# Moving the high-part rounding of the projection weights from the Pool engine to the Scalar engine in both mixer phases

A Trainium2 kernel in raw Bass, reviewed for correctness before it was run.

## The reference

~~~python
import jax, jax.numpy as jnp
from jax import lax
import numpy as np
D_MODEL = 1024
BATCH = 1
SEQ = 1024
DEPTH = 2
HEAD_DIM = 64
ROPE_THETA = 10000.0
RMS_EPS = 1e-6
MIX_HALF = D_MODEL // 2
A_HEADS = MIX_HALF // HEAD_DIM
A_KV_HEADS = 2
IDX_HEADS = 8
IDX_DIM = 64
DSA_TOPK = 256
Q_BLOCK = 128
B_HEAD_DIM = 128
B_HEADS = MIX_HALF // B_HEAD_DIM
B_CHUNK = 64
C_WIDTH = MIX_HALF
C_BLOCKS = 8
C_BLOCK_W = C_WIDTH // C_BLOCKS
CONV_WIDTH = 4
RG_C = 8.0
D_HEADS = MIX_HALF // HEAD_DIM
D_KV_HEADS = 2
WINDOW = 128
MLP_HIDDEN = 4 * D_MODEL
N_EVEN = (DEPTH + 1) // 2
N_ODD = DEPTH // 2
EVEN_SPLITS = (A_HEADS * HEAD_DIM, A_KV_HEADS * HEAD_DIM, A_KV_HEADS * HEAD_DIM,
               IDX_HEADS * IDX_DIM, IDX_DIM, IDX_HEADS,
               MIX_HALF, MIX_HALF, MIX_HALF, MIX_HALF)
ODD_SPLITS = (C_WIDTH, C_WIDTH, D_HEADS * HEAD_DIM, D_KV_HEADS * HEAD_DIM, D_KV_HEADS * HEAD_DIM)
kernel_name = 'hybrid_dsa_hgrn2_rglru_swa_trunk'
def rms_norm(x, g):
    xf = x.astype(jnp.float32)
    y = xf * lax.rsqrt(jnp.mean(xf * xf, axis=-1, keepdims=True) + RMS_EPS)
    return (y * g.astype(jnp.float32)).astype(x.dtype)
def split_cols(z, sizes):
    cuts = [int(c) for c in np.cumsum(sizes)[:-1]]
    return jnp.split(z, cuts, axis=-1)
def rope_tables(positions, dim):
    inv_freq = 1.0 / (ROPE_THETA ** (jnp.arange(0, dim, 2, dtype=jnp.float32) / dim))
    ang = positions.astype(jnp.float32)[..., None] * inv_freq
    return jnp.cos(ang)[:, :, None, :], jnp.sin(ang)[:, :, None, :]
def apply_rope(x, cos, sin):
    xf = x.astype(jnp.float32)
    x1, x2 = jnp.split(xf, 2, axis=-1)
    return jnp.concatenate([x1 * cos - x2 * sin, x2 * cos + x1 * sin], axis=-1).astype(x.dtype)
def dsa_attention(q, k, v, iq, ik, iw):
    b, s, h, dh = q.shape
    hkv = k.shape[2]
    grp = h // hkv
    topk = min(DSA_TOPK, s // 4)
    nblk = s // Q_BLOCK
    key_pos = jnp.arange(s)
    def blocks(a):
        return a.reshape(b, nblk, Q_BLOCK, *a.shape[2:]).swapaxes(0, 1)
    def block_fn(args):
        qb, iqb, iwb, qpos = args
        sc = jnp.einsum('bqhd,bsd->bqhs', iqb, ik).astype(jnp.float32)
        score = jnp.einsum('bqhs,bqh->bqs', jax.nn.relu(sc) * IDX_DIM ** -0.5,
                           iwb.astype(jnp.float32) * IDX_HEADS ** -0.5)
        causal = key_pos[None, :] <= qpos[:, None]
        score = jnp.where(causal[None], score, -jnp.inf)
        _, sel = lax.top_k(score, topk)
        valid = sel <= qpos[None, :, None]
        ksel = jax.vmap(lambda kb, ib: kb[ib])(k, sel)
        vsel = jax.vmap(lambda vb, ib: vb[ib])(v, sel)
        qg = qb.reshape(b, Q_BLOCK, hkv, grp, dh)
        logits = jnp.einsum('bqgrd,bqkgd->bqgrk', qg, ksel).astype(jnp.float32) * dh ** -0.5
        logits = jnp.where(valid[:, :, None, None, :], logits, -jnp.inf)
        p = jax.nn.softmax(logits, axis=-1)
        o = jnp.einsum('bqgrk,bqkgd->bqgrd', p.astype(vsel.dtype), vsel)
        return o.reshape(b, Q_BLOCK, h * dh)
    qpos_blocks = jnp.arange(s).reshape(nblk, Q_BLOCK)
    out = lax.map(block_fn, (blocks(q), blocks(iq), blocks(iw), qpos_blocks))
    return out.swapaxes(0, 1).reshape(b, s, h * dh)
def hgrn2(q, f_logit, i, lb):
    b, s, _ = q.shape
    nc = s // B_CHUNK
    qf = jax.nn.silu(q.astype(jnp.float32))
    f = lb + (1.0 - lb) * jax.nn.sigmoid(f_logit.astype(jnp.float32))
    kf = 1.0 - f
    logf = jnp.log(f)
    def chunks(a):
        return a.astype(jnp.float32).reshape(b, nc, B_CHUNK, B_HEADS, B_HEAD_DIM).transpose(1, 0, 3, 2, 4)
    qc, kc, vc = chunks(qf), chunks(kf), chunks(i)
    bc = jnp.cumsum(chunks(logf), axis=3)
    tri = jnp.tril(jnp.ones((B_CHUNK, B_CHUNK), dtype=bool))
    def step(state, xs):
        qt, kt, vt, bt = xs
        rel = jnp.where(tri[None, None, :, :, None],
                        bt[:, :, :, None, :] - bt[:, :, None, :, :], -jnp.inf)
        att = jnp.einsum('bhtd,bhsd,bhtsd->bhts', qt, kt, jnp.exp(rel))
        o = jnp.einsum('bhts,bhsv->bhtv', att, vt) + \
            jnp.einsum('bhtd,bhdv->bhtv', qt * jnp.exp(bt), state)
        b_last = bt[:, :, -1:, :]
        new_state = jnp.exp(b_last[:, :, 0, :])[..., None] * state + \
            jnp.einsum('bhsd,bhsv->bhdv', kt * jnp.exp(b_last - bt), vt)
        return new_state, o
    state0 = jnp.zeros((b, B_HEADS, B_HEAD_DIM, B_HEAD_DIM), jnp.float32)
    _, o = lax.scan(step, state0, (qc, kc, vc, bc))
    return o.transpose(1, 0, 3, 2, 4).reshape(b, s, B_HEADS, B_HEAD_DIM)
def causal_depthwise_conv(x, w, bias):
    y = lax.conv_general_dilated(x, w[:, None, :].astype(x.dtype), window_strides=(1,),
                                 padding=[(CONV_WIDTH - 1, 0)],
                                 dimension_numbers=('NWC', 'WIO', 'NWC'),
                                 feature_group_count=x.shape[-1])
    return y + bias.astype(x.dtype)
def rg_lru(x, wr, br, wi, bi, lam):
    b, s, c = x.shape
    xf = x.astype(jnp.float32)
    xb = xf.reshape(b, s, C_BLOCKS, C_BLOCK_W)
    r = jax.nn.sigmoid(jnp.einsum('bsnc,ncd->bsnd', xb, wr.astype(jnp.float32)).reshape(b, s, c)
                       + br.astype(jnp.float32))
    ig = jax.nn.sigmoid(jnp.einsum('bsnc,ncd->bsnd', xb, wi.astype(jnp.float32)).reshape(b, s, c)
                        + bi.astype(jnp.float32))
    log_a = -RG_C * r * jax.nn.softplus(-lam.astype(jnp.float32))
    a = jnp.exp(log_a)
    u = jnp.sqrt(-jnp.expm1(2.0 * log_a)) * (ig * xf)
    def combine(left, right):
        a1, b1 = left
        a2, b2 = right
        return a1 * a2, a2 * b1 + b2
    _, h = lax.associative_scan(combine, (a, u), axis=1)
    return h.astype(x.dtype)
def swa_with_sinks(q, k, v, sinks):
    b, s, h, dh = q.shape
    hkv = k.shape[2]
    grp = h // hkv
    nb = s // WINDOW
    qb = q.reshape(b, nb, WINDOW, hkv, grp, dh)
    def with_prev(a):
        ab = a.reshape(b, nb, WINDOW, hkv, dh)
        prev = jnp.concatenate([jnp.zeros_like(ab[:, :1]), ab[:, :-1]], axis=1)
        return jnp.concatenate([prev, ab], axis=2)
    kk, vv = with_prev(k), with_prev(v)
    logits = jnp.einsum('bnqgrd,bnkgd->bngrqk', qb, kk).astype(jnp.float32) * dh ** -0.5
    qi = jnp.arange(WINDOW)[:, None]
    kj = jnp.arange(2 * WINDOW)[None, :]
    diff = WINDOW + qi - kj
    band = (diff >= 0) & (diff < WINDOW)
    key_abs = jnp.arange(nb)[:, None, None] * WINDOW + kj[None] - WINDOW
    mask = band[None] & (key_abs >= 0)
    logits = jnp.where(mask[None, :, None, None], logits, -jnp.inf)
    sink = sinks.astype(jnp.float32).reshape(hkv, grp)[None, None, :, :, None, None]
    m = jnp.maximum(jnp.max(logits, axis=-1, keepdims=True), sink)
    p = jnp.exp(logits - m)
    p = p / (jnp.sum(p, axis=-1, keepdims=True) + jnp.exp(sink - m))
    o = jnp.einsum('bngrqk,bnkgd->bnqgrd', p.astype(vv.dtype), vv)
    return o.reshape(b, s, h * dh)
def setup_inputs(seed: int = 0) -> dict:
    key = jax.random.key(seed)
    ks = jax.random.split(key, 26)
    f32 = jnp.float32
    def nrm(k, shape, scale):
        return jax.random.normal(k, shape, f32) * scale
    x = jax.random.normal(ks[0], (BATCH, SEQ, D_MODEL), f32)
    offsets = jax.random.randint(ks[1], (BATCH, 1), 0, 2048, dtype=jnp.int32)
    positions = offsets + jnp.arange(SEQ, dtype=jnp.int32)[None, :]
    lam_target = jax.random.uniform(ks[17], (N_ODD, C_WIDTH), f32, minval=0.9, maxval=0.999)
    lam_base = lam_target ** (1.0 / RG_C)
    return {
        'x': x,
        'positions': positions,
        'norm_mix_g': 1.0 + nrm(ks[2], (DEPTH, D_MODEL), 0.05),
        'norm_mlp_g': 1.0 + nrm(ks[3], (DEPTH, D_MODEL), 0.05),
        'even_w_in': nrm(ks[4], (N_EVEN, D_MODEL, sum(EVEN_SPLITS)), D_MODEL ** -0.5),
        'even_w_out': nrm(ks[5], (N_EVEN, D_MODEL, D_MODEL), D_MODEL ** -0.5),
        'a_q_norm_g': 1.0 + nrm(ks[6], (N_EVEN, HEAD_DIM), 0.05),
        'a_k_norm_g': 1.0 + nrm(ks[7], (N_EVEN, HEAD_DIM), 0.05),
        'b_lb_logits': nrm(ks[8], (N_EVEN + 1, MIX_HALF), 0.5),
        'b_out_norm_g': 1.0 + nrm(ks[9], (N_EVEN, B_HEAD_DIM), 0.05),
        'odd_w_in': nrm(ks[10], (N_ODD, D_MODEL, sum(ODD_SPLITS)), D_MODEL ** -0.5),
        'odd_w_out': nrm(ks[11], (N_ODD, D_MODEL, D_MODEL), D_MODEL ** -0.5),
        'c_conv_w': nrm(ks[12], (N_ODD, CONV_WIDTH, C_WIDTH), CONV_WIDTH ** -0.5),
        'c_conv_b': nrm(ks[13], (N_ODD, C_WIDTH), 0.01),
        'c_rgate_w': nrm(ks[14], (N_ODD, C_BLOCKS, C_BLOCK_W, C_BLOCK_W), C_BLOCK_W ** -0.5),
        'c_rgate_b': nrm(ks[15], (N_ODD, C_WIDTH), 0.01),
        'c_igate_w': nrm(ks[16], (N_ODD, C_BLOCKS, C_BLOCK_W, C_BLOCK_W), C_BLOCK_W ** -0.5),
        'c_igate_b': nrm(ks[18], (N_ODD, C_WIDTH), 0.01),
        'c_lambda': jnp.log(lam_base) - jnp.log1p(-lam_base),
        'd_q_norm_g': 1.0 + nrm(ks[19], (N_ODD, HEAD_DIM), 0.05),
        'd_k_norm_g': 1.0 + nrm(ks[20], (N_ODD, HEAD_DIM), 0.05),
        'd_sinks': nrm(ks[21], (N_ODD, D_HEADS), 0.5),
        'mlp_w_up': nrm(ks[22], (DEPTH, D_MODEL, MLP_HIDDEN), D_MODEL ** -0.5),
        'mlp_w_down': nrm(ks[23], (DEPTH, MLP_HIDDEN, D_MODEL), MLP_HIDDEN ** -0.5),
    }
def reference(x, positions, norm_mix_g, norm_mlp_g, even_w_in, even_w_out, a_q_norm_g, a_k_norm_g,
              b_lb_logits, b_out_norm_g, odd_w_in, odd_w_out, c_conv_w, c_conv_b, c_rgate_w, c_rgate_b,
              c_igate_w, c_igate_b, c_lambda, d_q_norm_g, d_k_norm_g, d_sinks, mlp_w_up, mlp_w_down):
    b, s, _ = x.shape
    cos, sin = rope_tables(positions, HEAD_DIM)
    cos_i, sin_i = rope_tables(positions, IDX_DIM)
    lb_all = jnp.cumsum(jax.nn.softmax(b_lb_logits.astype(jnp.float32), axis=0), axis=0)
    for layer in range(DEPTH):
        h = rms_norm(x, norm_mix_g[layer])
        if layer % 2 == 0:
            j = layer // 2
            z = h @ even_w_in[j]
            aq, ak, av, iq, ik, iw, bq, bf, bi, bg = split_cols(z, EVEN_SPLITS)
            aq = apply_rope(rms_norm(aq.reshape(b, s, A_HEADS, HEAD_DIM), a_q_norm_g[j]), cos, sin)
            ak = apply_rope(rms_norm(ak.reshape(b, s, A_KV_HEADS, HEAD_DIM), a_k_norm_g[j]), cos, sin)
            av = av.reshape(b, s, A_KV_HEADS, HEAD_DIM)
            iq = apply_rope(iq.reshape(b, s, IDX_HEADS, IDX_DIM), cos_i, sin_i)
            ik = apply_rope(ik[:, :, None, :], cos_i, sin_i)[:, :, 0, :]
            o_a = dsa_attention(aq, ak, av, iq, ik, iw)
            o_b = rms_norm(hgrn2(bq, bf, bi, lb_all[j]), b_out_norm_g[j]).reshape(b, s, MIX_HALF)
            o_b = (o_b * jax.nn.silu(bg.astype(jnp.float32))).astype(x.dtype)
            mix = jnp.concatenate([o_a.astype(x.dtype), o_b], axis=-1) @ even_w_out[j]
        else:
            j = layer // 2
            z = h @ odd_w_in[j]
            cg, cx, dq, dk, dv = split_cols(z, ODD_SPLITS)
            xc = causal_depthwise_conv(cx, c_conv_w[j], c_conv_b[j])
            o_c = jax.nn.gelu(cg) * rg_lru(xc, c_rgate_w[j], c_rgate_b[j], c_igate_w[j], c_igate_b[j], c_lambda[j])
            dq = apply_rope(rms_norm(dq.reshape(b, s, D_HEADS, HEAD_DIM), d_q_norm_g[j]), cos, sin)
            dk = apply_rope(rms_norm(dk.reshape(b, s, D_KV_HEADS, HEAD_DIM), d_k_norm_g[j]), cos, sin)
            dv = dv.reshape(b, s, D_KV_HEADS, HEAD_DIM)
            o_d = swa_with_sinks(dq, dk, dv, d_sinks[j])
            mix = jnp.concatenate([o_c.astype(x.dtype), o_d.astype(x.dtype)], axis=-1) @ odd_w_out[j]
        x = x + mix
        h = rms_norm(x, norm_mlp_g[layer])
        x = x + jnp.square(jax.nn.relu(h @ mlp_w_up[layer])) @ mlp_w_down[layer]
    return x
_drawn_inputs = setup_inputs
def setup_inputs(seed=0):
    import zlib
    import numpy as np
    out = dict(_drawn_inputs(seed))
    spreads = {}
    factors = {'a_q_norm_g': 8.0,
     'a_k_norm_g': 8.0,
     'c_conv_b': 4.077,
     'c_rgate_b': 64.0,
     'c_igate_b': 43.707,
     'd_q_norm_g': 8.0,
     'd_k_norm_g': 8.0,
     'd_sinks': 64.0}
    for name, (base, spread) in spreads.items():
        noise = np.random.default_rng([zlib.crc32(name.encode()), seed]).standard_normal(out[name].shape)
        drawn = base * np.exp(spread * noise) if base else spread * noise
        out[name] = __import__('jax').numpy.asarray(drawn.astype(out[name].dtype))
    for name, factor in factors.items():
        out[name] = (out[name] * factor).astype(out[name].dtype)
    return out
~~~

## The kernel before

This version passed the check below.

Parts that the change does not touch are left out, as marked.

~~~python
from contextlib import ExitStack
import math
import numpy as np
import concourse.bass as bass
from concourse import mybir
ALU = mybir.AluOpType
ACT = mybir.ActivationFunctionType
AX_X = mybir.AxisListType.X
F32 = mybir.dt.float32
F32R = mybir.dt.float32r
BF16 = mybir.dt.bfloat16
F16 = mybir.dt.float16
I32 = mybir.dt.int32
I8 = mybir.dt.int8
I16 = mybir.dt.int16
U16 = mybir.dt.uint16
P = 128
S = 1024
D = 1024
T = S // P
KC = D // P
HT = S // 2
HID = 4 * D
HD = 64
NH = 8
TOPK = 256
EPS = 1e-6
BIG = 1e30
MLP_GROUP = 4
MLP_ITERS = HID // P // MLP_GROUP
S_UNITS, S_SUMS, S_ITERS = 4 + 7, 4 * 7, MLP_ITERS - 1
MLP_UNITS, MLP_SUMS = S_UNITS * S_ITERS + 8, S_SUMS * S_ITERS + 16
A_Q, A_K, A_V = 0, 512, 640
I_Q, I_K = 768, 1280
B_Q, B_F, B_I, B_G = 1352, 1864, 2376, 2888
C_G, C_X, D_Q, D_K, D_V = 0, 512, 1024, 1536, 1664
R_GMIX, R_GMLP, R_CONVB, R_RB, R_IB, R_LAM, R_CONVW, R_LB, R_GB, R_AQ, R_AK, R_DQ, R_DK = (
    0, 16, 32, 36, 40, 44, 48, 64, 72, 73, 74, 75, 76)
N_ROWS = 77
# ... lines 40 to 51 left out
def build(nc, a, inv_freq, out):
    with ExitStack() as ctx:
        base = (nc.sbuf_base + 31) // 32 * 32
        KB = 1024
        def at(name, off, shape, dt=F32):
            return nc.alloc_sbuf_tensor_at(name, shape, dt, offset=base + off)
        def sem(name):
            return ctx.enter_context(nc.semaphore(name))
        R_H, R_WH, R_WL, R_RAW, R_X, R_U, R_C = 0, 64 * KB, 96 * KB, 128 * KB, 136 * KB, 168 * KB, 200 * KB
# ... lines 61 to 104 left out
        SCOFF = [0, 128]
# ... lines 106 to 158 left out
        RING = 4
# ... lines 160 to 187 left out
        ps = ctx.enter_context(nc.psum_tensor("ps", [P, 8, 512], F32))
        signs = at("signs", R_X, [P, 1024], I8)
        scr_v = nc.dram_tensor("scr_v", (P, T, 512), F32, kind="Internal").ap()
        scr_g = nc.dram_tensor("scr_g", (P, 4, S), F32, kind="Internal").ap()
        scr_cs = nc.dram_tensor("scr_cs", (P, 2, S), F32, kind="Internal").ap()
# ... lines 193 to 211 left out
        N_OUT = KC
# ... lines 213 to 217 left out
        U_ALL = U_MLP1 + MLP_UNITS
        LAST_SLOTS = (1, 2, 3, 0, 4, 5, 1, 2)
        def slot_of(n):
            if n < U_OUT0:
                return n % 4
# ... lines 223 to 240 left out
        def dmas_of(n):
# ... lines 242 to 247 left out
            return 1
        landed, landed_mlp, so_far = [], {}, [0, 0, 0, 0]
        for n in range(U_ALL):
            if n in (U_MLP0, U_MLP1):
                landed_mlp[n] = list(so_far)
                so_far = [c + 32 * S_ITERS for c in so_far]
            if not in_halves(n):
                so_far[n % 2] += 16 * dmas_of(n)
            landed.append(so_far[n % 2])
        raw_landed = [sem(f"raw_landed{i}") for i in range(4)]
        sums_ready, shared_zero, u_positive = sem("sums_ready"), sem("shared_zero"), sem("u_positive")
        w_hi_ready, w_ready = sem("w_hi_ready"), sem("w_ready")
        x_landed = [sem(f"x_landed{t}") for t in range(T)]
        own_act, own_dve, own_pool = sem("own_act"), sem("own_dve"), sem("own_pool")
# ... lines 262 to 289 left out
        N_CONST_DMAS = 16
        N_VALUES = 2 * (1 + 4 + 1)
        L_KL_ARG, L_KL_EXP, L_KL_PROD, L_KL_TURN, L_KL_COPY = 0, 2, 3, 3, 6
        L_QE_EXP, L_QE_PROD, L_LAST, L_SPLIT = 4, 5, 6, 6
        R_OUT, R_SQUARE, R_STATE, R_ROOT, R_NORM, R_TURN, R_GATE, R_HIGH, R_LOW = 1, 4, 5, 6, 7, 6, 9, 10, 11
        READ_LAG = 3
        HG_SLOTS = 7 * T + R_LOW + 1
# ... lines 297 to 304 left out
        H_MLP0 = 2 * len(MIX0)
        H_MIX1 = H_MLP0 + 2 * MLP_GROUP * MLP_ITERS
        H_MLP1 = H_MIX1 + 2 * len(MIX1)
        G_OUT0, G_MLP0 = 0, 16
        G_OUT1 = G_MLP0 + MLP_SUMS
# ... lines 310 to 317 left out
        def unit_used(n):
            if n < U_OUT0:
                return proj_done, 2 * n + 2
            if n < U_MLP0:
                return down_done, G_OUT0 + 16
            if n < U_MIX1:
                j = n - (U_MIX1 - 8)
                return (proj_done, H_MLP0 + 8 * S_ITERS + 2 * j + 2) if j < 4 else (down_done, G_OUT1)
            if n < U_OUT1:
                return proj_done, H_MIX1 + 2 * (n - U_MIX1) + 2
            if n < U_MLP1:
                return down_done, G_OUT1 + (16 if n < U_OUT1 + 4 else 32)
            j = n - (U_ALL - 8)
            return (proj_done, H_MLP1 + 8 * S_ITERS + 2 * j + 2) if j < 4 else (down_done, G_MLP1 + MLP_SUMS)
        S_TARGETS = (((1, 1), (1, 0)), ((1, 0),), (None,), (None, (0, 0)), ((0, 0),), ((1, 1), (0, 1)), ((0, 1),))
        S_SLOTS = (4, 0, 1, 2, 3, 4, 0)
        S_UP = ((1, 1), (2, 1), (3, 1), (0, 1), (0, 0), (1, 0), (2, 0), (3, 0))
        S_OPERAND = (0, 1, 2, 0, 1, 2, 0)
# ... lines 336 to 339 left out
        SC_ITEMS = [(q, bk, h) for q in range(2, T) for bk in range((q * P + P + 511) // 512) for h in range(NH)]
        def last_uses(n):
            for first, layer in ((U_MLP0, 0), (U_MLP1, 1)):
                j = n - first - S_UNITS * S_ITERS
# ... lines 344 to 348 left out
        SC_FIRST, SC_HALVES = 12, 8
        SC_PER = -(-len(SC_ITEMS) // SC_HALVES)
# ... lines 351 to 353 left out
        BIT_FIRST, BITS = SC_FIRST + SC_HALVES + 1, 31
        HIGH_BITS, LOW_BITS = 15, 16
        LEVELS = HIGH_BITS + 1 + LOW_BITS
        LONG = range(5, T)
        def key_blocks(layer, q):
            return list(range(q + 1)) if layer == 0 else list(range(max(q - 1, 0), q + 1))
        TILES = [[(q, g, kb) for q in range(T) for g in range(2) for kb in key_blocks(l, q)] for l in range(2)]
        FIRST = [[sum(t[0] < q for t in TILES[l]) for q in range(T + 1)] for l in range(2)]
        LAST = [[max(n for n, t in enumerate(TILES[l]) if t[:2] == (u // 2, u % 2)) for u in range(2 * T)]
                for l in range(2)]
        LAG, N_QUERY_BUFS = 2, (2, 3)
        STEPS = [len(TILES[l]) + LAG + 4 for l in range(2)]
        N_BANKS = [[(len(key_blocks(l, q)) * P + 511) // 512 for q in range(T)] for l in range(2)]
        MAXES = [[(q, g, h, b) for q in range(T) for g in range(2) for h in range(4) for b in range(N_BANKS[l][q])]
                 for l in range(2)]
        EARLIER = [dict.fromkeys(att, 0), dict.fromkeys(att, 2 * T)]
# ... lines 370 to 373 left out
        MAX_BANKS = [(0, 1, 4, 7), (0, 1)]
# ... lines 375 to 404 left out
        def _(sp):
            def load_unit(n, pieces):
                if n >= 2:
                    sp.wait_ge(w_ready, n - 1)
                dst = w_raw[:, n % 2, :].rearrange("p (k c) -> p k c", k=KC)
                for where, src in pieces:
                    d = w_raw[:, n % 2, :]
                    if len(src.shape) == 3:
                        d = dst if where is None else dst[:, :, where]
                    sp.dma_start(d, src).then_inc(raw_landed[n % 2], 16)
            for t in range(T):
                sp.dma_start(x[:, t, :], a["x"][0, t * P:(t + 1) * P, :]).then_inc(x_landed[t], 16)
# ... lines 417 to 442 left out
            def load_out(first, w, before_fifth):
                for j in range(N_OUT):
# ... lines 445 to 451 left out
                    for g in range(2):
                        r = j // 4 * 512 + g * 4 * HD + j % 4 * HD
                        sp.dma_start(w_raw[half(g), n % 2, :], w[0, r:r + HD, :]).then_inc(raw_landed[n % 2], 16)
            def load_mlp(first, layer):
                up = a["mlp_w_up"][layer].rearrange("(k p) c -> p k c", p=P)
# ... lines 457 to 459 left out
                with sp.Fori(0, S_ITERS) as i:
                    for r, j in enumerate((1, 2, 3, 0)):
                        sp.wait_ge(w_ready, S_UNITS * i + (first + r - 3))
                        sp.dma_start(raws[r].rearrange("p (k c) -> p k c", k=KC), up[:, :, bass.ds((4 * i + j) * P, P)]) \
                            .then_inc(raw_landed[r], 16)
                    for r, (k, c) in enumerate(((0, 0), (1, 0), (0, 1), (1, 1))):
                        sp.wait_ge(w_ready, S_UNITS * i + (first + r + 1))
                        sp.dma_start(raws[r].rearrange("p (k c) -> p k c", k=2),
                                     dn[:, bass.ds(4 * i + 2 * k, 2), c * HT:(c + 1) * HT]).then_inc(raw_landed[r], 16)
                for j in range(8):
                    n, k = first + S_UNITS * S_ITERS + j, 4 * S_ITERS + j % 4
                    if j < 4:
                        load_unit(n, [(None, up[:, :, k * P:(k + 1) * P])])
                    else:
                        load_unit(n, [(None, dn[:, k, :])])
            load_out(U_OUT0, a["even_w_out"], (att["o_lo"], T))
            load_mlp(U_MLP0, 0)
            for n, (_, _, pieces) in enumerate(MIX1):
                load_unit(U_MIX1 + n, pieces)
                if n == 1:
                    sp.wait_ge(gw_zero, 1)
                    for i, w in enumerate(("c_rgate_w", "c_igate_w")):
                        blocks = a[w][0].rearrange("(n two) c d -> two c n d", two=2)
                        for par in range(2):
                            rows_ = slice(par * HD, par * HD + HD)
                            sp.dma_start(gw[rows_, 4 * i:4 * i + 4, rows_], blocks[par]).then_inc(gw_landed, 16)
            load_out(U_OUT1, a["odd_w_out"], (att["o_lo"], 2 * T))
            load_mlp(U_MLP1, 1)
            for t in range(T):
# ... lines 489 to 492 left out
        def _(pool):
# ... lines 494 to 502 left out
            def split_high(n, extra=None):
                pool.wait_ge(raw_landed[n % 2], landed[n])
                for used in last_uses(n):
                    pool.wait_ge(*used)
                if extra is not None:
                    pool.wait_ge(*extra)
                k = slot_of(n)
                g.tensor_tensor(w_hi[:, k, :], w_raw[:, n % 2, :], ones, ALU.mult).then_inc(w_hi_ready, 1)
            def split_low(n):
                k = slot_of(n)
                pool.wait_ge(w_hi_ready, n + 1)
                g.tensor_tensor(w_lo[:, k, :], w_raw[:, n % 2, :], w_hi[:, k, :].bitcast(F32),
                                ALU.subtract).then_inc(w_ready, 1)
            def split_unit(n, extra=None):
                split_high(n, extra)
                split_low(n)
            def split_mlp(layer):
                h0, g0, n0, u0, _, s0 = mlp_base(layer)
# ... lines 521 to 525 left out
                def low(i, order, slot, source):
                    pool.wait_ge(w_hi_ready, S_UNITS * i + (n0 + order))
                    g.tensor_tensor(w_lo[:, slot, :], source, w_hi[:, slot, :].bitcast(F32), ALU.subtract) \
                        .then_inc(w_ready, 1)
                def fp32(slot):
# ... lines 531 to 533 left out
                with pool.Fori(0, S_ITERS) as i:
                    for r, j in enumerate((1, 2, 3, 0)):
                        low(i, r + 1, j, raws[r])
                    for r in (2, 3):
                        pool.wait_ge(raw_landed[r], 32 * i + (l0[r] + 32))
                    pool.wait_ge(down_done, S_SUMS * i + (g0 - 4))
                    g.tensor_tensor(fp32(S_SLOTS[0]), raws[3], raws[2], ALU.subtract).then_inc(sums_ready, 1)
                    pool.wait_ge(raw_landed[0], 32 * i + (l0[0] + 32))
                    pool.wait_ge(sums_ready, 4 * i + (s0 + 1))
                    g.tensor_tensor(raws[2], raws[2], raws[0], ALU.subtract).then_inc(sums_ready, 1)
# ... lines 544 to 546 left out
                    g.tensor_tensor(fp32(S_SLOTS[2]), raws[3], raws[2], ALU.subtract).then_inc(sums_ready, 1)
                    pool.wait_ge(raw_landed[1], 32 * i + (l0[1] + 32))
                    pool.wait_ge(sums_ready, 4 * i + (s0 + 3))
                    g.tensor_tensor(fp32(S_SLOTS[1]), raws[1], fp32(S_SLOTS[2]), ALU.subtract).then_inc(sums_ready, 1)
# ... lines 551 to 561 left out
                for n in range(n0 + S_UNITS * S_ITERS, n0 + MLP_UNITS):
                    split_unit(n)
            for t, v in ((ident, 0.0), (head_ones, 0.0), (rot, 0.0), (epsc, EPS), (onec, 1.0)):
                own.link(g.memset(t[:], v))
# ... lines 566 to 572 left out
            window_and_causal_masks().then_inc(consts_built, 1)
            def spread_scales(q):
                pool.wait_ge(rq_ready, 1)
                if q == 0:
                    pool.wait_ge(sc_done, len(SC_ITEMS))
                if q >= 2:
                    pool.wait_ge(att["q_turned"], q - 1)
                g.tensor_tensor(rqb[:, q % 2, :].rearrange("p (h c) -> p h c", c=HD),
                                rq[:, 8 * q:8 * q + 8].unsqueeze(2).to_broadcast((P, 8, HD)),
                                onec[:].unsqueeze(2).to_broadcast((P, 8, HD)), ALU.mult).then_inc(rq_spread, 1)
            def forget(j, hf):
                tk = slice(hf * HT, (hf + 1) * HT)
                pool.wait_ge(proj_free, 2 * (15 + j) + hf + 1)
                if j == 3 and hf == 0:
                    pool.wait_ge(att["q_turned"], T)
                own.link(g.tensor_scalar(bT[:, j, tk], kf[:, j, tk], oml[:, j:j + 1], lb[:, j:j + 1], ALU.mult, ALU.add))
                g.tensor_scalar(kf[:, j, tk], bT[:, j, tk], -1.0, 1.0, ALU.mult, ALU.add).then_inc(forget_ready, 1)
            for n in range(U_OUT0 + 4):
                split_unit(n)
                if 13 <= n < 17:
                    for q in (2 * (n - 13), 2 * (n - 13) + 1):
                        spread_scales(q)
                if 19 <= n < 23:
                    for hf in range(2):
                        forget(n - 19, hf)
            def attention(layer, PF, PH, PL, diag):
                Z = EARLIER[layer]
                def diagonal(u):
                    q, i = divmod(u, 2)
                    c = 16 * (q % 2) + 8 * i
                    m = mx[:, c:c + 4] if layer == 0 else mb[:, c // 2:c // 2 + 4]
                    pool.wait_ge(att["m_ready"], Z["m_ready"] + u + 1)
                    if u >= 3:
                        pool.wait_ge(att["st_done"], Z["st_done"] + LAST[layer][u - 3] + 1)
                    g.tensor_tensor(by_head(diag[:, u % 3, :]), ident[:].unsqueeze(1).to_broadcast((P, 4, P)),
                                    m.unsqueeze(2).to_broadcast((P, 4, P)), ALU.mult).then_inc(att["diag_ready"], 1)
                for u in range(2):
# ... lines 610 to 628 left out
            for l in range(7):
                B = 1 << l
# ... lines 631 to 638 left out
            for n in range(7 * T):
# ... lines 640 to 650 left out
                    pool.wait_ge(hg["kl_exp"], c + 1)
                    g.tensor_tensor(heads(ek[:]), heads(ek[:]), kf[:, :, tk], ALU.mult).then_inc(hg["kl"], 1)
                if l == L_QE_PROD:
                    pool.wait_ge(hg["qe_exp"], c + 1)
                    g.tensor_tensor(heads(qe[:]), heads(qe[:]), qh[:, :, tk], ALU.mult).then_inc(hg["qe"], 1)
                if l == L_SPLIT:
                    unit = U_OUT0 + 4 + c // 2
                    if c == 0:
                        for c_ in range(T):
                            pool.wait_ge(*chunk_landed(c_))
                    if c % 2 == 0:
                        split_high(unit)
                    else:
                        split_low(unit)
            pool.wait_ge(hg["att_read"], 8 * T)
            window_and_causal_masks().then_inc(consts_built, 1)
            split_mlp(0)
            for n in range(U_MIX1, U_OUT1 + 4):
                split_unit(n)
                if n == U_MIX1:
                    pool.wait_ge(n_turned, 48)
                    g.memset(gw[:], 0.0).then_inc(gw_zero, 1)
            pool.wait_ge(sq_used, 20)
            pool.wait_ge(v_turned, N_VALUES)
            attention(1, PF1, PH1, PL1, diag1)
            pool.wait_ge(att["pv_done"], len(TILES[0]) + len(TILES[1]))
            pool.wait_ge(att["o_lo"], 2 * T)
            for n in range(U_OUT1 + 4, U_OUT1 + 8):
                split_unit(n)
            split_mlp(1)
        def x_ready(phase, t):
            if phase == 0:
                return x_landed[t], 16
            g0 = {1: G_OUT0, 2: G_MLP0 + S_SUMS * S_ITERS, 3: G_OUT1 + 16}[phase]
            return x_added, g0 + 2 * t + 2
        GAIN = [R_GMIX, R_GMLP, R_GMIX + 8, R_GMLP + 8]
        XN = [[xn, xn2], [xn, xn2], [xn], [xn, xn2]]
        @block.scalar
        def _(act):
            own = Count(act, own_act)
            s = nc.scalar
            def norm(phase):
                def high(t):
                    for b in range(2):
                        act.wait_ge(n_turned, phase * 16 + 2 * t + b + 1)
                        if phase == 0:
                            s.activation(h_hi[:, 4 * b:4 * b + 4, t * P:(t + 1) * P],
                                         ps[:, (2 * t + b) % 4, :].rearrange("p (k c) -> p k c", k=4), ACT.Copy) \
                                .then_inc(n_hi, 1)
                            continue
# ... lines 701 to 717 left out
            act.wait_ge(ct_turned, 1)
            s.activation(cT[:], ps[:, 7, 0:N_ROWS], ACT.Copy).then_inc(ct_ready, 1)
            act.wait_ge(small_arg, 1)
            s.activation(sm[:, 0:12], sm[:, 0:12], ACT.Exp).then_inc(small_exp, 1)
# ... lines 722 to 724 left out
            def rope_part(layer, kind, j, hf, p):
# ... lines 726 to 731 left out
                if gain is None:
                    s.activation(xg[:, r % 2, :], src, ACT.Copy).then_inc(proj_free, 1)
                else:
                    q = sq_index(layer, kind, j, hf)
# ... lines 736 to 747 left out
            def values_part(i, dst, p, buf):
                act.wait_ge(proj_done, p + 1)
                s.activation(buf, ps[:, p % 4, :], ACT.Copy).then_inc(proj_free, 1)
                act.wait_ge(v_turned, i + 1)
                s.activation(dst, ps[:, 5, :].rearrange("p (t c) -> p t c", t=4), ACT.Copy).then_inc(v_ready, 1)
            def attention(layer, Q, QS, K, KS, V, VH, PF, PH):
                Z, NQ, N = EARLIER[layer], N_QUERY_BUFS[layer], len(TILES[layer])
                def query_high(q):
# ... lines 756 to 758 left out
                    for g in range(2):
                        s.activation(by_head(QS[half(g), q % NQ, g, :]), Q[half(g), :, query_cols(q)], ACT.Copy) \
                            .then_inc(att["q_hi"], 1)
                def query_copy(q):
                    act.wait_ge(att["q_hi"], Z["q_hi"] + 2 * q + 2)
                    if q == 0:
                        for g in range(2):
                            s.activation(QS[half(1 - g), 0, g, :], QS[half(g), 0, g, :].bitcast(F32), ACT.Copy) \
                                .then_inc(q_copied[layer][0], 16)
                        return
# ... lines 769 to 771 left out
                def signs(q):
                    w = (q + 1) * P
                    blk = score[:, SCOFF[q]:SCOFF[q] + w]
                    s.activation(blk, blk, ACT.Copy, scale=sfl[:, q - 2:q - 1]).then_inc(signs_back, 1)
                def sink_exps(q):
                    for g in range(2):
# ... lines 778 to 780 left out
                query_high(0)
                s.activation(KS[half(0), 0, :], K[half(0), :], ACT.Copy).then_inc(att["k_hi"], 1)
                query_copy(0)
                s.activation(KS[half(1), 1, :], K[half(1), :], ACT.Copy).then_inc(att["k_hi"], 1)
                if layer == 0:
                    act.wait_ge(sg_saved[0], 64)
                    act.wait_ge(sg_saved[1], 64)
                    act.wait_ge(vb_saved, 16 * 8)
                act.wait_ge(att["k_lo"], Z["k_lo"] + 2)
                s.activation(VH[:, :, 0:3:2, :], V.rearrange("p t (g c) -> p t g c", g=2), ACT.Copy).then_inc(att["v_hi"], 1)
                for q in range(1, NQ):
                    query_high(q)
# ... lines 793 to 798 left out
                for n in range(STEPS[layer]):
# ... lines 800 to 806 left out
                    if u is not None and u % 2:
                        q = u // 2
                        act.wait_ge(att["o_norm"], Z["o_norm"] + q + 1)
                        s.activation(h_hi[block_outputs(layer, q)], by_head(ov[:, q % 2, :]), ACT.Copy) \
                            .then_inc(att["o_hi"], 1)
                    u = ends_at(layer, n - LAG)
                    if u is not None:
                        q, g = divmod(u, 2)
                        act.wait_ge(att["pv_done"], Z["pv_done"] + n - LAG + 1)
                        if q >= 2:
                            act.wait_ge(att["o_lo"], Z["o_lo"] + q - 1)
                        s.activation(ov[half(g), q % 2, :], ps[half(g), 5 + g, :], ACT.Copy)
                        s.activation(oz[half(g), q % 2, :], ps[half(1 - g), 5 + g, :], ACT.Copy).then_inc(att["o_copied"], 1)
                    q = block_begun(layer, n)
                    if q is not None:
# ... lines 822 to 828 left out
            def mlp(layer):
                h0, g0, n0, u0, q0, s0 = mlp_base(layer)
                l0 = landed_mlp[n0]
                def weights(slot, source):
                    s.activation(w_hi[:, slot, :], source, ACT.Copy).then_inc(w_hi_ready, 1)
                def operand(k, source):
                    s.activation(uo_hi[S_OPERAND[k]][:], source, ACT.Copy).then_inc(u_hi_ready, 1)
                def fp32(slot):
                    return w_sum[:, slot, :]
# ... lines 838 to 842 left out
                with act.Fori(0, S_ITERS) as i:
                    def sums_at(k):
                        act.wait_ge(down_done, S_SUMS * i + (g0 + k))
                    for r, j in enumerate((1, 2, 3, 0)):
                        act.wait_ge(raw_landed[r], 32 * i + (l0[r] + 16))
                        sums_at((-16, -12, -8, 0)[r])
                        weights(j, raws[r])
# ... lines 850 to 866 left out
                    for k in (3, 4):
                        if k == 4:
                            relu(i, 7)
                        act.wait_ge(raw_landed[k - 3], 32 * i + (l0[k - 3] + 32))
                        act.wait_ge(proj_done, 8 * i + (h0 + 4 + k))
                        weights(S_SLOTS[k], raws[k - 3])
# ... lines 873 to 877 left out
                    operand(4, quarter(0, 1))
                    act.wait_ge(raw_landed[3], 32 * i + (l0[3] + 32))
                    weights(S_SLOTS[6], raws[3])
                    sums_at(12)
# ... lines 882 to 897 left out
            def index_query_high(q):
                if q >= 4:
                    act.wait_ge(sc_done, max(n for n, i in enumerate(SC_ITEMS) if i[0] == q - 2) + 1)
                for par in range(2):
                    part = slice(par * HD, par * HD + HD)
                    s.activation(iqS[q % 2][part, par:8:2, :], iqT[part, :, q * P:(q + 1) * P], ACT.Copy) \
                        .then_inc(iq_hi, 1)
            def index_query_move(q):
                act.wait_ge(iq_lo, q - 1)
                for par in range(2):
                    part, other = slice(par * HD, par * HD + HD), slice((1 - par) * HD, (1 - par) * HD + HD)
                    act.dma_start(iqS[q % 2][other, par:8:2, :].bitcast(F32),
                                  iqL[part, :, q * P:(q + 1) * P].bitcast(F32)) \
                        .then_inc(iq_moved[q % 2], 16)
            def count_masks(p):
                level = p - BIT_FIRST
                if 0 <= level < LEVELS:
                    act.wait_ge(level_ready, level + 1)
                    for i, q in enumerate(reversed(LONG)):
                        w = (q + 1) * P
                        if level <= HIGH_BITS:
                            keys = halves(score[:, SCOFF[q]:SCOFF[q] + w], I16, 1)
                        else:
                            keys = low_keys[q][:]
                        if i:
                            act.wait_ge(level_counted, 3 * level + i)
                        s.activation(signs[:, 0:w], keys, ACT.Sign,
                                     bias=tkc[:, q - 2:q - 1], accum_out=cnt[:, q - 2:q - 1]).then_inc(level_counted, 1)
            for kind, j, _ in MIX0[:11]:
                for hf in range(2):
                    if p == SC_FIRST:
                        act.wait_ge(rope_done, rope_index(0, "ik", 0, 1) + 1)
                        act.dma_start(ikT[HD:P, :], ikT[0:HD, :]).then_inc(ik_copied, 16)
                        index_query_high(2)
                        index_query_high(3)
                        act.wait_ge(ik_copied, 16)
                        s.activation(ikH[:], ikT[:], ACT.Copy).then_inc(ik_hi, 1)
                        index_query_move(2)
                        index_query_move(3)
                    for n in sc_items(p):
                        q, bk, h = SC_ITEMS[n]
                        w = min(512, (q + 1) * P - bk * 512)
                        act.wait_ge(sc_done, n + 1)
                        if n >= 2:
                            act.wait_ge(sc_added, n - 1)
                        s.activation(rl[:, n % 2, 0:w], ps[:, 6 + n % 2, 0:w], ACT.Relu).then_inc(sc_read, 1)
                        if bk == 0 and h == 2 and 4 <= q + 1 < T:
# ... lines 945 to 949 left out
                        values_part(nv, va[:, 4 * hf:4 * hf + 4, :], p, vtmp[:])
                        nv += 1
                    else:
                        rope_part(0, kind, j, hf, p)
                    if kind == "ak":
                        if hf == 0:
                            query_root(0)
                        else:
                            key_root(0, 0)
                            key_root(0, 1)
                    if kind == "ik":
                        act.wait_ge(iw_turned, hf + 1)
                        s.activation(iw[:, 32 * hf:32 * hf + 32].rearrange("p (t c) -> p t c", t=4),
                                     ps[:, 6, :].rearrange("p (t c) -> p t c", t=4)[:, :, HD:HD + 8], ACT.Copy,
                                     scale=float(np.float32(HD ** -0.5) * np.float32(8 ** -0.5))) \
                            .then_inc(iw_ready, 1)
                    count_masks(p)
                    p += 1
            act.wait_ge(sc_added, len(SC_ITEMS))
            act.wait_ge(rope_done, len(ROPE0))
            act.wait_ge(cs_saved, 32)
            nb = 0
            for kind, j, _ in MIX0[11:]:
                if kind == "bi" and j == 2:
                    act.wait_ge(forget_ready, 8)
                    for i in range(4):
                        s.activation(bT[:, i, :], bT[:, i, :], ACT.Ln).then_inc(lf_ready, 1)
                for hf in range(2):
                    tk = slice(hf * HT, (hf + 1) * HT)
                    src = ps[:, p % 4, :]
                    act.wait_ge(proj_done, p + 1)
                    if kind == "bi":
                        s.activation(tmpB[:, 0, :], src, ACT.Copy).then_inc(proj_free, 1)
                        count_masks(p)
                        if nb >= 1:
                            act.wait_ge(vb_saved, 16 * nb)
                        act.wait_ge(v_turned, nv + 1)
                        s.activation(tmpB[:, 1, :], ps[:, 5, :], ACT.Copy).then_inc(v_ready, 1)
                        nv += 1
                        nb += 1
                        act.wait_ge(v_ready, nv)
                        act.dma_start(scr_v[:, 4 * hf:4 * hf + 4, j * P:(j + 1) * P],
                                      tmpB[:, 1, :].rearrange("p (t c) -> p t c", t=4)).then_inc(vb_saved, 16)
                    if kind == "bq":
                        s.activation(qf[:, j, tk], src, ACT.Silu).then_inc(proj_free, 1)
                    if kind == "bf":
                        s.activation(kf[:, j, tk], src, ACT.Sigmoid).then_inc(proj_free, 1)
                    if kind == "bg":
                        if j == 0 and hf == 0:
                            act.wait_ge(vb_saved, 16 * nb)
                        if j >= 1:
                            act.wait_ge(sg_saved[hf], 16 * j)
                        s.activation(tmpB[:, hf, :], src, ACT.Silu).then_inc(proj_free, 1)
                        act.wait_ge(proj_free, p + 1)
                        act.dma_start(scr_g[:, j, tk], tmpB[:, hf, :]).then_inc(sg_saved[hf], 16)
                    if kind != "bi":
                        count_masks(p)
                    p += 1
            act.wait_ge(proj_done, H_MLP0)
            act.wait_ge(n_lo, 16)
            act.wait_ge(proj_free, H_MLP0)
            attention(0, qT, QS0, kT, KS0, va, VH0, PF0, PH0)
            act.wait_ge(att["o_lo"], T)
            act.wait_ge(b_ready, 8)
            for c in range(T):
                tk = slice(c * P, (c + 1) * P)
                act.dma_start(bh[:, :, tk], bT[:, :, tk]).then_inc(chunk_landed(c)[0], 16)
                act.dma_start(qh[:, :, tk], qf[:, :, tk]).then_inc(chunk_landed(c)[0], 16)
                if c == 1:
                    act.dma_start(vB[:], scr_v).then_inc(vb_landed, 16)
                    act.dma_start(sbg[:], scr_g).then_inc(sg_landed, 16)
            for n in range(HG_SLOTS):
                c, l = divmod(n, 7)
                if c < T:
                    tk, B = slice(c * P, (c + 1) * P), 1 << l
                    e = cl[:, n % RING, :].rearrange("p (b j) -> p b j", j=2 * B)
                    act.wait_ge(hg["diff"], n + 1)
# ... lines 1027 to 1039 left out
                    if l == L_KL_COPY:
                        act.wait_ge(hg["kl_turned"], c + 1)
                        if c:
                            act.wait_ge(hg["s_done"], c)
                        s.activation(klT[:], ps[:, 4, :], ACT.Copy).then_inc(hg["klT"], 1)
                d = after_chunk(n, R_SQUARE)
                if d is not None:
# ... lines 1047 to 1056 left out
                if d is not None:
                    act.wait_ge(hg["o_full"], d + 1)
                    s.activation(h_hi[:, 4:8, d * P:(d + 1) * P], heads(vB[:, d, :]), ACT.Copy).then_inc(hg["o_hi"], 1)
            act.wait_ge(hg["o_lo"], T)
            for t in range(T):
# ... lines 1062 to 1079 left out
            def root(j):
                act.wait_ge(frac_ready, j + 1)
                s.activation(th[:], th[:], ACT.Sqrt).then_inc(root_ready, 1)
            p = H_MIX1
            for kind, j, _ in MIX1:
                for hf in range(2):
# ... lines 1086 to 1094 left out
                    elif kind == "cx":
                        act.wait_ge(proj_done, p + 1)
                        if j >= 1:
                            act.wait_ge(conv_done, j)
                        s.activation(xpad[:, 3 + hf * HT:3 + (hf + 1) * HT], src, ACT.Copy).then_inc(proj_free, 1)
                        if hf == 1 and j >= 1:
                            root(j - 1)
                    elif kind == "dv":
                        values_part(nv, dv[:, 4 * hf:4 * hf + 4, :], p, vtmp1[:])
                        nv += 1
                    else:
                        if kind == "dq" and j == 0 and hf == 0:
                            root(3)
                            act.wait_ge(oc_ready, 4)
                        rope_part(1, kind, j, hf, p)
                        if kind == "dk":
                            if hf == 0:
                                query_root(1)
                            key_root(1, hf)
                    p += 1
            for j in range(4):
                s.activation(h_hi[:, j, :], oc[:, j, :], ACT.Copy).then_inc(oc_hi, 1)
            act.wait_ge(oc_lo, 4)
            act.wait_ge(rope_done, len(ROPE0) + len(ROPE1))
            attention(1, dqT, QS1, dkT, KS1, dv, VH1, PF1, PH1)
            norm(3)
            mlp(1)
        @block.vector
        def _(dve):
            own = Count(dve, own_dve)
            v = nc.vector
            def norm_tile(phase, t):
                bufs = XN[phase]
                buf = bufs[t % len(bufs)]
                dve.wait_ge(n_sd, 8 * phase + t + 1)
                own.link(v.reciprocal(rstd[:, t:t + 1], sd[:, t:t + 1]))
                if t >= len(bufs):
                    dve.wait_ge(n_turned, 16 * phase + 2 * (t - len(bufs)) + 2)
                if phase == 0:
# ... lines 1134 to 1289 left out
            NB = T - 2
# ... lines 1291 to 1401 left out
            def attention(layer, Q, QS, QL, K, KS, V, VH, VL, identb, nearb):
                Z, NQ, N = EARLIER[layer], N_QUERY_BUFS[layer], len(TILES[layer])
# ... lines 1404 to 1632 left out
            def conv(j):
                w = [cT[:, R_CONVW + 4 * k + j:R_CONVW + 4 * k + j + 1] for k in range(4)]
                dve.wait_ge(proj_free, H_MIX1 + 4 * j + 2)
                if j:
                    dve.wait_ge(gate_done, j)
# ... lines 1638 to 1685 left out
        def _(pe):
# ... lines 1687 to 1824 left out
            def attention(layer, QS, QL, KS, VH, VL, PH, PL, diag, identb, nearb):
                Z, NQ, N = EARLIER[layer], N_QUERY_BUFS[layer], len(TILES[layer])
# ... lines 1827 to 2029 left out
            up_last(0)
            pe.wait_ge(proj_free, H_MIX1)
            down_last(0, turns=2)
            turn(2, T - 2)
# ... lines 2034 to 2072 left out
_INS = ["x", "positions", "norm_mix_g", "norm_mlp_g", "even_w_in", "even_w_out", "a_q_norm_g", "a_k_norm_g",
        "b_lb_logits", "b_out_norm_g", "odd_w_in", "odd_w_out", "c_conv_w", "c_conv_b", "c_rgate_w", "c_rgate_b",
        "c_igate_w", "c_igate_b", "c_lambda", "d_q_norm_g", "d_k_norm_g", "d_sinks", "mlp_w_up", "mlp_w_down"]
def kernel(**inputs):
# ... lines 2077 to 2080 left out
    for name in _INS:
        arr = np.ascontiguousarray(inputs[name])
        arrays[f"in_{name}"] = arr
        aps[name] = nc.dram_tensor(f"in_{name}", arr.shape, mybir.dt.from_np(arr.dtype), kind="ExternalInput").ap()
    steps = np.arange(0, HD, 2, dtype=np.float32) / np.float32(HD)
    freq = (np.float32(1.0) / np.power(np.float32(10000.0), steps)).astype(np.float32)
    arrays["inv_freq"] = np.tile(freq, P // 32).reshape(P, 1)
    inv_freq = nc.dram_tensor("inv_freq", (P, 1), F32, kind="ExternalInput").ap()
    out = nc.dram_tensor("out_0", (1, S, D), F32, kind="ExternalOutput").ap()
# ... lines 2090 to 2092 left out
~~~

## The change

Each weight unit of the mixer projections is split into a rounded high part and a low remainder, and Pool did both passes. The change has the Scalar engine write the high part for all but the first four units of each mixer projection phase, one unit after each projection item it drains and four units ahead. Pool then only subtracts to get the low part. The aim is to halve Pool's work per unit so that weight preparation keeps ahead of the projections.

~~~diff
--- before.py
+++ after.py
@@ -587,9 +587,12 @@
                     pool.wait_ge(att["q_turned"], T)
                 own.link(g.tensor_scalar(bT[:, j, tk], kf[:, j, tk], oml[:, j:j + 1], lb[:, j:j + 1], ALU.mult, ALU.add))
                 g.tensor_scalar(kf[:, j, tk], bT[:, j, tk], -1.0, 1.0, ALU.mult, ALU.add).then_inc(forget_ready, 1)
             for n in range(U_OUT0 + 4):
-                split_unit(n)
+                if 4 <= n < U_OUT0:
+                    split_low(n)
+                else:
+                    split_unit(n)
                 if 13 <= n < 17:
                     for q in (2 * (n - 13), 2 * (n - 13) + 1):
                         spread_scales(q)
                 if 19 <= n < 23:
@@ -665,9 +668,12 @@
             pool.wait_ge(hg["att_read"], 8 * T)
             window_and_causal_masks().then_inc(consts_built, 1)
             split_mlp(0)
             for n in range(U_MIX1, U_OUT1 + 4):
-                split_unit(n)
+                if U_MIX1 + 4 <= n < U_OUT1:
+                    split_low(n)
+                else:
+                    split_unit(n)
                 if n == U_MIX1:
                     pool.wait_ge(n_turned, 48)
                     g.memset(gw[:], 0.0).then_inc(gw_zero, 1)
             pool.wait_ge(sq_used, 20)
@@ -922,8 +928,13 @@
                         if i:
                             act.wait_ge(level_counted, 3 * level + i)
                         s.activation(signs[:, 0:w], keys, ACT.Sign,
                                      bias=tkc[:, q - 2:q - 1], accum_out=cnt[:, q - 2:q - 1]).then_inc(level_counted, 1)
+            def round_weights(n):
+                act.wait_ge(raw_landed[n % 2], landed[n])
+                for used in last_uses(n):
+                    act.wait_ge(*used)
+                s.activation(w_hi[:, slot_of(n), :], w_raw[:, n % 2, :], ACT.Copy).then_inc(w_hi_ready, 1)
             for kind, j, _ in MIX0[:11]:
                 for hf in range(2):
                     if p == SC_FIRST:
                         act.wait_ge(rope_done, rope_index(0, "ik", 0, 1) + 1)
@@ -964,8 +975,9 @@
                                      scale=float(np.float32(HD ** -0.5) * np.float32(8 ** -0.5))) \
                             .then_inc(iw_ready, 1)
                     count_masks(p)
                     p += 1
+                round_weights(p // 2 + 3)
             act.wait_ge(sc_added, len(SC_ITEMS))
             act.wait_ge(rope_done, len(ROPE0))
             act.wait_ge(cs_saved, 32)
             nb = 0
@@ -1004,8 +1016,10 @@
                         act.dma_start(scr_g[:, j, tk], tmpB[:, hf, :]).then_inc(sg_saved[hf], 16)
                     if kind != "bi":
                         count_masks(p)
                     p += 1
+                if p // 2 + 3 < U_OUT0:
+                    round_weights(p // 2 + 3)
             act.wait_ge(proj_done, H_MLP0)
             act.wait_ge(n_lo, 16)
             act.wait_ge(proj_free, H_MLP0)
             attention(0, qT, QS0, kT, KS0, va, VH0, PF0, PH0)
@@ -1111,8 +1125,11 @@
                             if hf == 0:
                                 query_root(1)
                             key_root(1, hf)
                     p += 1
+                n = U_MIX1 + (p - H_MIX1) // 2 + 3
+                if n < U_OUT1:
+                    round_weights(n)
             for j in range(4):
                 s.activation(h_hi[:, j, :], oc[:, j, :], ACT.Copy).then_inc(oc_hi, 1)
             act.wait_ge(oc_lo, 4)
             act.wait_ge(rope_done, len(ROPE0) + len(ROPE1))
~~~

## The check

The check is the build for the chip, then a run in the instruction-level simulator with its race detector on. The run must end, and the outputs must be finite and agree with the reference within bounds. The ways it can end:

A. it passes
B. a data race: two accesses to the same memory (SBUF, PSUM or DRAM) that nothing orders, a PSUM bank conflict among them
C. a semaphore race: a wait that different increments can meet, or an increment or clear that is not ordered with a wait and can change what the wait sees
D. deadlock or hang: instructions wait on each other for ever, whether the build finds the cycle, the simulator stops, or the run times out
E. NaN or inf turns up in an output or on the way
F. wrong values: finite, but they differ from the reference by more than the check allows
G. a read of memory that was never written or still holds another tile's data, or an access out of bounds
H. the build refuses the kernel: no space, an operand or instruction that the hardware rules do not allow, or a check of the builder such as low-precision accumulation
I. the chip stops the program with an error

## The review, before the run

**Unit coverage.** After item k, `p // 2 + 3` equals k+4. The first loop (11 items) rounds units 4 to 14. The second rounds 15 upward while below `U_OUT0`, which is 27 from the 54 half-items implied by `forget` and the bi/bq/bf/bg groups. Pool skips exactly `4 <= n < U_OUT0`. MIX1 matches too: Act covers `U_MIX1+4` to `U_OUT1-1`. Each unit still gives one `w_hi_ready` increment, so totals hold. Safe.

**w_raw.** Act reads it after `raw_landed[n % 2] >= landed[n]`. The next load into that half waits `w_ready >= n+1`, so it follows `split_low(n)`, which follows Act's copy. Safe.

**w_hi and w_lo slots.** `split_low` no longer runs behind a Pool wait on `last_uses`. Its wait `w_hi_ready >= n+1` covers this for n >= 4: Pool supplies only four increments of the phase, so the count must include Act's increment for n, issued after `last_uses(n)` and the landing. Pool's old read of the slot in `split_low(n-4)` precedes Act's overwrite through load n's `w_ready >= n-1`. Safe.

**w_hi_ready at the hand-over from Pool to Act.** Two engines now increment this semaphore inside one phase.
- Pool issues `split_high(3)`, then `split_low(3)` with `pool.wait_ge(w_hi_ready, 4)`. The intended four increments are units 0 to 3.
- Act's `round_weights(4)` waits for `raw_landed[0]` to reach `landed[4]`. SP issued that load after `w_ready >= 3`, which proves only the low parts of units 0, 1 and 2.
- `last_uses(4)` should be the previous use of slot 0, `(proj_done, 2)`. That needs only unit 0's weights.
- Item 0's two projection halves show Act nothing visible about unit 3.

So Pool's increment for unit 3 and Act's increment for unit 4 are unordered. The count can reach 4 as units 0, 1, 2 and 4 while `split_high(3)` is still waiting for its DMA or running. The wait in `split_low(3)` would then pass, and Pool would subtract a `w_hi` slot 3 not yet finished. Loads 3 and 4 are on different semaphores, and DMA completion is not FIFO per issuing engine (the Trainium skill, "DMA: Bandwidth & Descriptors"). Typical timing puts unit 3 far earlier, but no edge guarantees it.

The same gap recurs at `U_MIX1+3` and `U_MIX1+4`: the load proves only `w_ready >= U_MIX1+3`, that is the low part of `U_MIX1+2`.

**Hand-over from Act back to Pool.** `split_high(U_OUT0)` follows `split_low(U_OUT0-1)`, which has waited for all Act increments. Safe. The existing MLP hand-over is covered by `norm` needing the finished output projection. The new early hand-over has no such dependency.

**Deadlock.** After item k, Act waits for load k+4, hence `split_low(k+2)`, hence Pool's work through iteration k+1.
- `forget` at n=19 to 22 needs items 15 to 18, already drained, and at n=22 also `q_turned` to reach 8.
- `spread_scales` at n=13 to 16 needs `q_turned` up to 6. After item 15 Act therefore depends on PE having turned six blocks. PE may run two units ahead through the four banks, which fits the old bound on where those turns sit.
- Vector's interleaving of turns with the bit levels is not shown, so some doubt remains.
- MIX1 has no comparable Pool block beyond `gw_zero`, which precedes it.

**Numerics and build.** `ACT.Copy` into `w_hi` is already what `weights` does in the MLP. The low part is subtracted from the actual rounded value, so the split stays consistent. Shapes match and PSUM is not touched. No new uninitialised read arises on the intended order.

**Least trusted place:** the shared `w_hi_ready` count between `split_unit(3)` on Pool and `round_weights(4)` on Act.

Chances: A 15%, B 7%, C 64%, D 9%, E 1%, F 2%, G 1%, H 1%, I 0%.

Forecast: C

## The result

The version failed with a semaphore race.

~~~text
SemaphoreRace: Activation (I-1860) increments semaphore 107:w_hi_ready from 4 to 5 and is not ordered after Pool (I-655)'s wait for it >= 4, which can be met by Pool (I-653) (incremented it to 4) and also by this update: on hardware the wait may pass after either.
~~~

## The repair

A later version passed the same check. Against the failing version:

~~~diff
--- before.py
+++ after.py
@@ -924,18 +924,20 @@
                         if level <= HIGH_BITS:
                             keys = halves(score[:, SCOFF[q]:SCOFF[q] + w], I16, 1)
                         else:
                             keys = low_keys[q][:]
                         if i:
                             act.wait_ge(level_counted, 3 * level + i)
                         s.activation(signs[:, 0:w], keys, ACT.Sign,
                                      bias=tkc[:, q - 2:q - 1], accum_out=cnt[:, q - 2:q - 1]).then_inc(level_counted, 1)
             def round_weights(n):
+                if n in (4, U_MIX1 + 4):
+                    act.wait_ge(w_ready, n)
                 act.wait_ge(raw_landed[n % 2], landed[n])
                 for used in last_uses(n):
                     act.wait_ge(*used)
                 s.activation(w_hi[:, slot_of(n), :], w_raw[:, n % 2, :], ACT.Copy).then_inc(w_hi_ready, 1)
             for kind, j, _ in MIX0[:11]:
                 for hf in range(2):
                     if p == SC_FIRST:
                         act.wait_ge(rope_done, rope_index(0, "ik", 0, 1) + 1)
                         act.dma_start(ikT[HD:P, :], ikT[0:HD, :]).then_inc(ik_copied, 16)
~~~

## Why

**The fault.** After the change two engines increment `w_hi_ready` in the same phase: Pool in `split_high(n)` for units 0 to 3, and Act in `round_weights(n)` for units 4 to 26. Pool's `split_low(n)` still waits on a bare count, `pool.wait_ge(w_hi_ready, n + 1)`.

**Matching the message.**
- The count starts at 0. Pool's `split_high(0)` to `split_high(3)` are its first four increments, so Pool I-653, which "incremented it to 4", is `split_high(3)`.
- Pool's wait for `>= 4`, I-655, is in `split_low(3)`.
- Act's first increment of this semaphore is `round_weights(4)`, called after item 0 because `p // 2 + 3` is then 4. It is I-1860, "from 4 to 5".

In the reported run Pool came first. The detector objects that nothing forces that order.

**What orders Act.** `round_weights(4)` waits for `landed[4]` on `raw_landed[0]`. SP issues that load behind `sp.wait_ge(w_ready, n - 1)`, here 3, which proves `split_low(2)` and nothing about unit 3. By `unit_used`, the earlier use of slot 0 is unit 0's projections, `2 * n + 2` = 2. Part of the body of `last_uses` is left out, but the message confirms that nothing on Act's path supplies the edge.

The fourth increment may therefore be unit 3's, or unit 4's arriving early on top of 0, 1 and 2. In the second case `split_low(3)` is released without proof that `split_high(3)` has finished.

**Why only the boundary.** From unit 5 to unit 26, the increment that meets Pool's wait for unit n-1 and the next one, for unit n, both come from Act in program order. Before unit 4 all come from Pool. At unit `U_OUT0`, Pool's new increment follows its own wait on Act's last one. The gap is the step from Pool to Act, and `U_MIX1 + 4` has the same shape: load `U_MIX1 + 4` proves only `w_ready >= U_MIX1 + 3`. The tool stopped at the first, so a failure there alone was not run.

**The repair.** The new lines are:

`if n in (4, U_MIX1 + 4):`
`act.wait_ge(w_ready, n)`

A `w_ready` count of 4 needs the increment of `split_low(3)`, which Pool issues only after its wait for `w_hi_ready >= 4`. Act's increment to 5 thus comes after that wait, and only `split_high(3)` can supply the fourth count. The same holds at `U_MIX1 + 4`, since `w_ready` also counts by unit number.

This is a cure and not a silencing: the missing edge is added, and the wait again means what it says. The wait adds no cycle at unit 4: in the printed code `split_high(3)` and `split_low(3)` wait for load 3, which needs `w_ready >= 2`, and Pool reaches them before any unit whose high part comes from Act. The repaired version passed.

The rest of `round_weights`, the calls to it and the Pool branches that pick `split_low` or `split_unit` are unchanged by the repair. The landing wait, `last_uses` and the copy are not at fault.

**Not settled.** No run shows a wrong value coming from the early release. Repairing unit 4 only, or giving Act a semaphore of its own, is not run.

## On a chip

The early release is possible on a chip: if load 3 lands late, Act's increment can make the fourth count, and `split_low(3)` then starts behind `split_high(3)` without a wait for its completion. Whether wrong bytes follow is not shown: the Trainium skill, "GPSIMD Engine Reference", says program order does not hold when a Pool instruction reads partitions that a different core has just written, but here both instructions cover the same partitions, so each core reads only partitions that it wrote itself, and the page does not say whether those writes have landed by then. The real loss is that the wait no longer proves the data is there, and this rests on the code and that page, not on a run.

## The review in hindsight

The forecast was right, and the review named the exact pair, `split_unit(3)` against `round_weights(4)`. The deciding step was to ask what load 4 proves: "SP issued that load after `w_ready >= 3`, which proves only the low parts of units 0, 1 and 2." It carried the same arithmetic to `U_MIX1+4`, and the repair guards just these two units.

One passage is loose: "while `split_high(3)` is still waiting for its DMA or running. The wait in `split_low(3)` would then pass". Pool's stream is in order, so `split_low(3)` cannot pass its wait while `pool.wait_ge(raw_landed[n % 2], landed[n])` in `split_high(3)` still blocks. The subtraction still queues behind the multiply. What is lost is proof of the multiply's completion, a narrower hazard than the passage suggests.

The deadlock doubt was left open at 9%. The repaired version, which has the same schedule and one more wait at each of two units, ran to the end.

## What to carry to other kernels

When work that increments a counting semaphore is moved from one engine to another part-way through a sequence, check the first increment of the new producer against the last waits on the old producer's counts. A correct total is not enough: ask what each of the new producer's own waits proves, by number, and whether it includes the wait on the old producer's count, or all the increments that this wait counts. If it falls short, make the new producer wait for a signal that the consumer raises after that wait, check that the added wait closes no cycle, and ask the same at every place where the hand-over happens.
